# A change to a kernel

A Trainium2 kernel in Tile. Each change is traced through the code before it is run; then its result is given, and at the end why.

## The inputs

From the reference program:

~~~python
D_MODEL = 1024
BATCH = 1
SEQ = 256
DEPTH = 2
HEAD_DIM = 64
N_RET_HEADS = 6
N_ATTN_HEADS = 6
N_GMLP_GROUPS = 4
GMLP_GROUP_DIM = 64
RET_WIDTH = N_RET_HEADS * HEAD_DIM
ATTN_WIDTH = N_ATTN_HEADS * HEAD_DIM
GMLP_WIDTH = N_GMLP_GROUPS * GMLP_GROUP_DIM
MIX_WIDTH = RET_WIDTH + ATTN_WIDTH + GMLP_WIDTH
IN_PROJ_WIDTH = 4 * RET_WIDTH + 3 * ATTN_WIDTH + 2 * GMLP_WIDTH
RET_CHUNK = 128
GMLP_CHUNK = 128
DILATED_PATTERNS = ((128, 1), (512, 4), (2048, 16))
ROPE_THETA = 10000.0
FFN_HIDDEN = ((8 * D_MODEL + 3 * 256 - 1) // (3 * 256)) * 256
EPS = 1e-6
DEPTH_2 = 1
GRID_W = 64
CTX_LEN = 256
SSD_EXPAND = 2
D_INNER = SSD_EXPAND * D_MODEL
SSD_HEADDIM = 64
SSD_HEADS = D_INNER // SSD_HEADDIM
SSD_GROUPS = 4
SSD_STATE = 128
SSD_CONV = 5
SSD_CHUNK = 128
D_BC = SSD_GROUPS * SSD_STATE
D_XBC = D_INNER + 2 * D_BC
POOL_WINDOWS = (2, 4, 8, 16)
POOL_WIDTH = D_MODEL
POOL_GROUPS = len(POOL_WINDOWS)
POOL_GROUP_DIM = POOL_WIDTH // POOL_GROUPS
MOE_GROUPS = 4
def setup_inputs(seed=0):
    out = dict(first_inputs(seed))
    for name, value in second_inputs(seed + 1).items():
        if name != "x":
            out[name + "_2"] = value
    return out
def setup_inputs(seed=0):
    import zlib
    import numpy as np
    out = dict(_drawn_inputs(seed))
    spreads = {}
    factors = {'ctx_2': 8.0,
     'c_ctx_2': 8.0,
     'b_gate_2': 6.802,
     'conv_b_2': 57.187,
     'd_skip_2': 64.0,
     'ssd_norm_g_2': 5.235,
     'ln2_b_2': 2.971,
     'b_router_group_2': 20.561,
     'b_router_expert_2': 8.0}
    for name, (base, spread) in spreads.items():
        noise = np.random.default_rng([zlib.crc32(name.encode()), seed]).standard_normal(out[name].shape)
        drawn = base * np.exp(spread * noise) if base else spread * noise
        out[name] = __import__('jax').numpy.asarray(drawn.astype(out[name].dtype))
    for name, factor in factors.items():
        out[name] = (out[name] * factor).astype(out[name].dtype)
    return out
~~~

## The kernel

This version passes the check below. Parts that the changes do not touch are left out, as marked.

~~~python
import math
from contextlib import ExitStack
import numpy as np
import concourse.bass as bass
import concourse.tile as tile
from concourse import mybir
F32 = mybir.dt.float32
F32R = mybir.dt.float32r
I32 = mybir.dt.int32
AF = mybir.ActivationFunctionType
OP = mybir.AluOpType
AX = mybir.AxisListType
PSUM = bass.MemoryType.PSUM
P = 128
S = 256
# ... lines 16 to 23 left out
ALPHA = 2.0 ** 0.25
# ... lines 25 to 46 left out
V_CB = 160
# ... lines 48 to 68 left out
def consts():
# ... lines 70 to 76 left out
    t = np.arange(S)[:, None]
    s = np.arange(S)[None, :]
# ... lines 79 to 87 left out
    for h in range(NH):
        g = 1.0 - 2.0 ** (-5.0 - h)
        d = np.arange(S)[None, :] - p[:, None]
        dm[:, h] = np.where(d >= 0, g ** np.maximum(d, 0), 0.0) * 0.125
    pm = np.zeros((S, 4, S), np.float64)
    r, q = np.arange(S) // 64, np.arange(S) % 64
    for g, k in enumerate((2, 4, 8, 16)):
# ... lines 95 to 99 left out
        pm[:, g, :] = (w - np.eye(S)).T
    return {
        "cst": c,
        "dmask": np.concatenate([dm.reshape(P, NH * 256), ab], 1).astype(np.float32),
        "pmat": np.ascontiguousarray(pm.reshape(2, P, 4, S).transpose(1, 0, 2, 3)).reshape(P, 2048).astype(np.float32),
    }
def prep(inputs):
# ... lines 107 to 116 left out
    za = np.stack([np.stack([kpn(w_in[l][:, c:c + 384], 4, 384)[0] for _, c in Z_CHUNKS]) for l in range(DEPTH)])
# ... lines 118 to 139 left out
    o["vr"] = np.ascontiguousarray(wr.reshape(8, P, 36).transpose(1, 0, 2)).reshape(P, 288)
    o["ctxT"] = np.ascontiguousarray(a["ctx_2"][0].T.reshape(8, P, S).transpose(1, 0, 2)).reshape(P, 2048)
# ... lines 142 to 163 left out
Z_INDEX = {n: i for i, (n, _) in enumerate(Z_CHUNKS)}
class Task:
    def __init__(self, gen):
        self.gen, self.due, self.after, self.done = gen, 0.0, None, False
# ... lines 168 to 177 left out
class Emit:
    def __init__(self, ctx, tc, A, out):
# ... lines 180 to 185 left out
        self.per = ec(tc.tile_pool(name="per", bufs=1))
# ... lines 187 to 194 left out
        self.pr = ec(tc.tile_pool(name="pr", bufs=1))
        self.mw = ec(tc.tile_pool(name="mw", bufs=1))
# ... lines 197 to 199 left out
        per, pr = self.per, self.pr
        self.x = [per.tile([P, D], F32, name=f"x{t}") for t in range(2)]
        self.cp = per.tile([P, C_N - C_ID], F32, name="cp")
        self.ident, self.io64, self.io8 = (self.cp[:, a - C_ID:b - C_ID]
# ... lines 204 to 215 left out
        self.vr = pr.tile([P, 288], F32, name="vr")
# ... lines 217 to 251 left out
    def mm(self, out, l, r, start=True, stop=True, cost=1.0):
        self.nc.tensor.matmul(out, l, r, start=start, stop=stop)
        n = 1
        for v in out.shape[1:]:
            n *= v
        self.clk += cost * max(n, 64) * (1 if r.dtype == F32R else 4) / 2400.0
    def tr(self, out, src, ident=None):
        self.nc.tensor.transpose(out, src, self.ident if ident is None else ident)
        self.clk += 0.21
    def mm3(self, ps, lh, ll, rh, rl, first, last):
        self.mm(ps, lh, rh, first, False)
        self.mm(ps, lh, rl, False, False)
        self.mm(ps, ll, rh, False, last)
# ... lines 265 to 284 left out
    def pump(self):
# ... lines 286 to 289 left out
        while self.nsp < NSPL:
# ... lines 291 to 305 left out
            self.nc.scalar.activation(hi, s, AF.Copy)
# ... lines 307 to 337 left out
    def ps(self, pool):
        self.n += 1
        return pool.tile([P, 512], F32, tag=pool.name, name=f"{pool.name}{self.n}_{self.ph}")
    def pA(self):
        return self.ps(self.pa)
    def pB(self):
        return self.ps(self.pb)
    def pT(self):
        return self.ps(self.pt)
    def a4(self, name, dt=F32):
        self.n += 1
        return self.ar.tile([P, 1024], dt, tag="a4", name=f"{name}_{self.n}")
    def b4(self, name):
        self.n += 1
        return self.ar2.tile([P, 1024], F32, tag="b4", name=f"{name}_{self.n}")
    def m(self, n=512, dt=F32):
        self.n += 1
        return self.mp.tile([P, 512], dt, tag="m", name=f"m_{self.n}")[:, :n]
# ... lines 356 to 359 left out
    def quarter(self, name, dt=F32R):
        return self.a4(name, dt).rearrange("p (k s) -> p k s", k=4)
    def pair(self, name):
        return Pair([self.quarter(name + "h"), self.quarter(name + "h")],
                    [self.quarter(name + "l"), self.quarter(name + "l")])
    def split(self, src, hi, lo):
        self.nc.scalar.activation(hi, src, AF.Copy)
        self.nc.vector.tensor_tensor(lo, src, hi.bitcast(F32), op=OP.subtract)
    def rstd(self, out, ssq, scale, eps, n):
        self.nc.vector.tensor_scalar(out, ssq, scale, eps, op0=OP.mult, op1=OP.add)
# ... lines 370 to 379 left out
    def natural(self, X, ps, key, n, kh, first, last):
        for i in range(2):
            hi, lo = self.half(key, i)
            for t in range(2):
                sl = slice(t * P, (t + 1) * P)
                for k in range(2):
                    kk = 4 * kh + 2 * i + k
                    c = slice(k * n, (k + 1) * n)
                    self.mm3(ps[t], X.h(kk)[:, sl], X.l(kk)[:, sl], hi[:, c], lo[:, c],
                             first and i == 0 and k == 0, last and i == 1 and k == 1)
            self.done()
    def natural_last(self, X, ps, key, n, kh):
        w = [self.half(key, i) for i in range(2)]
        for t in range(2):
            sl = slice(t * P, (t + 1) * P)
            for k in range(4):
                hi, lo = w[k // 2]
                c = slice((k % 2) * n, (k % 2 + 1) * n)
                self.mm3(ps[t], X.h(4 * kh + k)[:, sl], X.l(4 * kh + k)[:, sl], hi[:, c], lo[:, c], False, k == 3)
        self.done(2)
    def columns(self, ps, key, i, xs):
        hi, lo = self.half(key, i)
        n = len(xs)
        for k, (xh, xl) in enumerate(xs):
            c = slice(k * P, (k + 1) * P)
            self.mm3(ps, hi[:, c], lo[:, c], xh, xl, k == 0, k == n - 1)
        self.done()
    def transposes(self, src, k0):
        ps = self.pT()
        for k in range(2):
            for t in range(2):
                self.tr(ps[:, k * 256 + t * P:k * 256 + (t + 1) * P], src[t][:, (k0 + k) * P:(k0 + k + 1) * P])
        return ps.rearrange("p (k s) -> p k s", k=2)
    def scaled_split(self, ps, X, o, g):
        c = [self.vec[:, g + i:g + i + 1] for i in range(2)]
        for i in range(2):
            self.nc.scalar.activation(X.h(o + i), ps[:, i], AF.Copy, scale=c[i])
        for i in range(2):
            self.nc.vector.scalar_tensor_tensor(X.l(o + i), ps[:, i], c[i], X.h(o + i).bitcast(F32), op0=OP.mult, op1=OP.subtract)
    def transpose_scaled(self, src, X, gcol, k0=0, k1=8, dst0=None):
        d = k0 if dst0 is None else dst0
        for k in range(k0, k1, 2):
            ps = self.transposes(src, k)
            self.scaled_split(ps, X, d + k - k0, gcol + k)
            yield 0.8
    def make_plan(self):
# ... lines 426 to 438 left out
        for l in range(DEPTH):
            u = 0
            for nm in Z_ORDER:
                for kh in range(2):
                    if nm == "gg":
                        w(("z", l, nm, kh), A["wzb"][l, kh])
                    else:
                        w(("z", l, nm, kh), A["wza"][l, Z_INDEX[nm], kh], 1536)
# ... lines 447 to 491 left out
    def rope_tables(self):
        nc, per = self.nc, self.pr
# ... lines 494 to 514 left out
        for off, i in ((math.pi / 2, 0), (0.0, 1)):
# ... lines 516 to 524 left out
            for j in range(2):
                nc.scalar.activation(self.cs[:, :, i, j, :], v, AF.Sin, scale=-1.0 if j == 0 and i == 1 else 1.0)
    def post_add(self, ps, g):
# ... lines 528 to 531 left out
        for n in range(2):
            sl = slice(n * 512, (n + 1) * 512)
# ... lines 534 to 538 left out
    def gain_row(self, row):
        g = self.a4("gain")
        self.nc.gpsimd.dma_start(g, self.A["rows"][row:row + 1, :].partition_broadcast(P))
        return g
    def ffn_norm(self, l, hx):
# ... lines 544 to 547 left out
        xn = [self.a4("xn"), self.a4("xn")]
# ... lines 549 to 551 left out
        yield from self.transpose_scaled(xn, hx, V_GFFN + 8 * l)
    def z_norm(self, l, hx):
        nc = self.nc
        yield from self.transpose_scaled(self.x, hx, V_GMIX + 8 * l)
# ... lines 556 to 564 left out
    def rope(self, ps, dst):
# ... lines 566 to 576 left out
        for p0, np_ in ((0, 2), (2, 1)):
            pt = self.pT()
            for p in range(np_):
                for t in range(2):
                    self.tr(pt[:, p * 256 + t * P:p * 256 + (t + 1) * P], rot[t][:, (p0 + p) * P:(p0 + p + 1) * P])
            nc.scalar.activation(dst[:, p0:p0 + np_, :], pt[:, :np_ * 256].rearrange("p (a s) -> p a s", a=np_), AF.Copy)
            yield 0.8
    def group_norm(self, dst, src, t, ng, wait):
        nc = self.nc
        m, r = self.small(t, ng), self.small(t, ng)
        sv = self.a4("sq")[:, :t * ng * 64].rearrange("p (t g d) -> p t g d", t=t, g=ng)
# ... lines 588 to 596 left out
    def weigh(self, py, j, sT, v, h):
        hs = slice(h * 64, (h + 1) * 64)
        self.mm(py[:, 0, j, :], sT[:, 0:128], v[:, 0, hs])
        self.mm(py[:, 1, j, :], sT[:, 128:256], v[:, 0, hs], True, False)
        self.mm(py[:, 1, j, :], sT[:, 256:384], v[:, 1, hs], False, True)
    def heads_bank(self):
        return self.pA().rearrange("p (t j d) -> p t j d", t=2, d=64)
    def retention(self, qT, kT, vv, tv, ry):
        nc = self.nc
        def scores(p):
            sp = [self.pB(), self.pB()]
            for a, e, k in ((0, 256, 0), (256, 384, 1)):
                for i in range(2):
                    b = 64 * i
                    self.mm(sp[i][:, a:e], kT[b:b + 64, p, k * P:(k + 1) * P], qT[b:b + 64, p, k * P:256], cost=0.5)
# ... lines 612 to 624 left out
        py = None
        for p in range(3):
# ... lines 627 to 633 left out
            if p > 0:
                h0, nh = (0, 4) if p == 1 else (4, 2)
                for t in range(2):
                    nc.scalar.activation(ry[:, t, h0:h0 + nh, :], py[:, t, 0:nh, :], AF.Copy)
        yield 1.0
        yield from self.group_norm(ry, ry, 2, NH, (1.0, 1.5))
    def attention(self, qT, kT, v, tv, Y):
        nc = self.nc
        mx, den = self.small(2, NH), self.small(2, NH)
        def scores(p):
            sp = [self.pB(), self.pB()]
            for a, e, q in ((0, 128, 0), (128, 384, 1)):
                for i in range(2):
                    b = 64 * i
                    self.mm(sp[i][:, a:e], qT[b:b + 64, p, q * P:(q + 1) * P], kT[b:b + 64, p, 0:e - a], cost=0.5)
            cur = []
            for i in range(2):
                h = 2 * p + i
                s = self.m(384)
                for t, a, e in ((0, 0, 128), (1, 128, 384)):
                    nc.vector.tensor_tensor_reduce(out=s[:, a:e], in0=sp[i][:, a:e], in1=self.ab[:, a:e],
                                                   scale=0.125, scalar=-3e38, op0=OP.add, op1=OP.max,
# ... lines 656 to 659 left out
        def exps(cur):
            for s, h in cur:
                for t, a, e in ((0, 0, 128), (1, 128, 384)):
                    nc.scalar.activation(s[:, a:e], s[:, a:e], AF.Exp, bias=mx[:, t, h:h + 1],
# ... lines 664 to 667 left out
        def turn(s):
            tp = self.pT()
            for i in range(3):
                self.tr(tp[:, i * P:(i + 1) * P], s[:, i * P:(i + 1) * P])
            pT = self.m(384)
            nc.vector.tensor_copy(pT, tp[:, :384])
            return pT
        cur = scores(0)
        yield 1.2
        py = None
        for p in range(3):
# ... lines 679 to 691 left out
            for pT, h in pts:
                self.weigh(py, h % 4, pT, v, h)
            cur = nxt
            if p > 0:
                h0, nh = (0, 4) if p == 1 else (4, 2)
                for t in range(2):
                    nc.vector.tensor_tensor(Y[t][:, Y_ATT + h0 * 64:Y_ATT + (h0 + nh) * 64].rearrange("p (h d) -> p h d", h=nh),
                                            py[:, t, 0:nh, :], den[:, t, h0:h0 + nh, None].to_broadcast([P, nh, 64]), op=OP.mult)
            yield 0.5
    def gmlp(self, l, ps, Y):
# ... lines 702 to 705 left out
        for t in range(2):
            nc.scalar.activation(gv[:, t].rearrange("p g d -> p (g d)"), ps[t][:, 256:512], AF.Gelu_apprx_tanh,
                                 scale=self.rs[:, t:t + 1])
            nc.scalar.activation(u[:, t, :], ps[t][:, 0:256], AF.Gelu_apprx_tanh, scale=self.rs[:, t:t + 1])
# ... lines 710 to 712 left out
        pm = self.pT()
        for g in range(4):
            self.mm(pm[:, g * 128:(g + 1) * 128], self.wsT[:, (l * 4 + g) * P:(l * 4 + g + 1) * P],
# ... lines 716 to 724 left out
    def layer(self, l):
        nc = self.nc
        self.ph = "z%d" % l
        hx = self.hx
        Y = [self.a4("Y"), self.a4("Y")]
# ... lines 730 to 733 left out
        def y_front():
            yield ta
            yield tg
            yx.hi.append(self.quarter("yh"))
            yx.lo.append(self.quarter("yl"))
            for k0 in (0, 2):
                ps = self.transposes(Y, k0)
                self.split(ps, *yx.two(k0))
                yield 0.5
        def y_back():
            yield tr
# ... lines 745 to 748 left out
            yx.hi.append(self.quarter("yh"))
            yx.lo.append(self.quarter("yl"))
            for k0 in (4, 6):
                ps = self.transposes(Y, k0)
                self.split(ps, *yx.two(k0))
                yield 0.5
        for nm in Z_ORDER:
            n = 512 if nm == "gg" else 384
            ps = [self.pA()[:, :n], self.pA()[:, :n]]
            for kh in range(2):
                self.natural(hx, ps, ("z", l, nm, kh), n, kh, kh == 0, kh == 1)
# ... lines 760 to 762 left out
            if nm[1] in "qk":
                qk[nm] = self.a4(nm)[:, :768].rearrange("p (a s) -> p a s", a=3)
                tq[nm] = self.spawn(self.rope(ps, qk[nm]))
            elif nm[1] == "v":
                vv[nm] = self.a4(nm)[:, :768].rearrange("p (t d) -> p t d", t=2)
                for t in range(2):
                    nc.scalar.activation(vv[nm][:, t, :], ps[t], AF.Copy, scale=self.rs[:, t:t + 1])
            elif nm == "gg":
                tg = self.spawn(self.gmlp(l, ps, Y))
            else:
                srg, th = [self.m(384), self.m(384)], [self.m(384), self.m(384)]
                for t in range(2):
                    nc.scalar.activation(th[t], ps[t], AF.Tanh, scale=self.rsh[:, t:t + 1])
                    nc.scalar.activation(srg[t], ps[t], AF.Copy, scale=self.rsh[:, t:t + 1])
                for t in range(2):
                    nc.vector.scalar_tensor_tensor(srg[t], th[t], 1.0, srg[t], op0=OP.add, op1=OP.mult)
            if nm == "av":
# ... lines 780 to 783 left out
            if nm == "rk":
                ry = self.a4("ry")[:, :768].rearrange("p (t h d) -> p t h d", t=2, h=NH)
# ... lines 786 to 790 left out
                tr = self.spawn(ret())
            if nm == "rv":
# ... lines 793 to 798 left out
        po = [[None] * 2 for _ in range(2)]
        for n in range(2):
            for t in range(2):
                po[t][n] = self.pA()
            self.natural(yx, [po[0][n], po[1][n]], ("wo", l, n, 0), 512, 0, True, False)
        self.join(tb)
        self.natural(yx, [po[0][0], po[1][0]], ("wo", l, 0, 1), 512, 1, False, True)
        self.natural_last(yx, [po[0][1], po[1][1]], ("wo", l, 1, 1), 512, 1)
# ... lines 807 to 810 left out
        hx = self.pair("h")
        def chain():
            yield from self.post_add(po, g)
            yield from self.ffn_norm(l, hx)
# ... lines 815 to 818 left out
        pf = [[self.pA() for _ in range(2)] for _ in range(2)]
        def down(jj, last=False):
# ... lines 821 to 823 left out
            for a in range(2):
                if not last:
                    w = {a: self.half(key, a)}
                for b in range(2):
                    t, kt = (a, b) if last else (b, a)
                    sl = slice(t * P, (t + 1) * P)
                    (fh, fl), (wh, wl), k = fs[2 * jj + kt], w[kt], 2 * jj + kt
                    for n in range(2):
                        c = slice(n * 512, (n + 1) * 512)
# ... lines 833 to 839 left out
        xs = [(hx.h(k), hx.l(k)) for k in range(8)]
        for j in range(NJ):
            pg, pu = self.pB()[:, :256], self.pB()[:, :256]
            self.columns(pg, ("wgu", l, j), 0, xs)
            f = self.m()
            nc.scalar.activation(f[:, 0:256], pg, AF.Tanh, scale=0.5)
# ... lines 846 to 857 left out
    def start(self):
        nc, A = self.nc, self.A
        self.hx = self.pair("h")
        self.ada_start()
        self.join(self.spawn(self.transpose_scaled(self.x, self.hx, V_GMIX)))
# ... lines 863 to 873 left out
        nc.scalar.dma_start(self.vr, A["vr"])
# ... lines 875 to 882 left out
    def first_block(self):
        for l in range(DEPTH):
            pf, g = self.layer(l)
            self.hx = self.pair("h")
            def chain():
                yield from self.post_add(pf, g)
                if l + 1 < DEPTH:
                    yield from self.z_norm(l + 1, self.hx)
                else:
                    yield from self.mix_input(self.hx)
# ... lines 893 to 897 left out
    def ada_start(self):
        nc, A, per = self.nc, self.A, self.pr
# ... lines 900 to 903 left out
        for i in range(2):
            c = self.vec[:, V_C + 8 * i:V_C + 8 * i + 8]
            nc.scalar.activation(th, c, AF.Tanh, scale=0.5)
# ... lines 907 to 915 left out
    def ada_step(self):
# ... lines 917 to 919 left out
        ps = self.pT()
        for j in range(4):
            self.mm(ps[32 * j:32 * j + 32, :], self.csil[:, k, :], raw[:, j * 512:(j + 1) * 512], cost=0.25)
        self.raw_done()
        nc.vector.tensor_tensor(self.modrow, self.modrow, ps, op=OP.add)
# ... lines 925 to 938 left out
    def mod_columns(self, modrow):
        nc = self.nc
        yield 1.5
        for t in range(4):
            pt = self.pT()
            self.tr(pt[:, :P], modrow[:, t * P:(t + 1) * P])
# ... lines 945 to 948 left out
    def dt_a(self, X, raw, dt, a):
        nc = self.nc
        ps = self.pT()
        for t in range(2):
            sl = slice(t * P, (t + 1) * P)
            for k in range(8):
                for i, h in enumerate((X.h(k), X.l(k))):
                    self.mm(ps[:, t * 64:(t + 1) * 64], h[:, sl].bitcast(F32), raw[:, k * 64:(k + 1) * 64],
# ... lines 957 to 965 left out
        nc.scalar.activation(e, e, AF.Exp, scale=-1.0)
# ... lines 967 to 977 left out
    def conv_start(self, ps, ct):
        b = self.m()
        self.nc.scalar.activation(b[:, 0:256], ps, AF.Copy)
        self.nc.scalar.activation(b[:, 256:512], ps, AF.Identity, scale=self.vec[:, V_CW + ct * 5 + 2:V_CW + ct * 5 + 3],
                                  bias=self.vec[:, V_CB + ct:V_CB + ct + 1])
        return b
    def conv_rest(self, b, ct, dst=None, wait=YC):
        nc = self.nc
        u, acc = b[:, 0:256], b[:, 256:512]
        for k in (0, 1, 3, 4):
            d = k - 2
            o0, o1 = max(0, -d), S - max(0, d)
# ... lines 990 to 994 left out
        nc.vector.scalar_tensor_tensor(acc if dst is None else dst, u, 1.0, acc, op0=OP.add, op1=OP.mult)
# ... lines 996 to 1005 left out
    def ctx_prep(self):
# ... lines 1007 to 1028 left out
        ps = self.pT()
        for t in range(2):
            o = ps[:, t * 64:t * 64 + 32]
            self.mm(o, self.cst[:, C_SF:C_SF + P], a[:, t, 0:32], True, t == 1)
            if t == 0:
                self.mm(o, self.ones, a[:, 1, 0:32], False, True)
            o = ps[:, t * 64 + 32:t * 64 + 64]
            self.mm(o, self.cst[:, C_SB:C_SB + P], a[:, t, 32:64], True, t == 0)
            if t == 1:
                self.mm(o, self.ones, a[:, 0, 32:64], False, True)
        nc.scalar.activation(self.cwt, ps[:, :128].rearrange("p (t h) -> p t h", t=2), AF.Exp)
        nc.vector.tensor_tensor(self.cwt, self.cwt, dt, op=OP.mult)
    def ctx_unit(self, u):
        for i in range(2):
            ps = self.pB()[:, :256]
            self.columns(ps, ("cx", u), i, self.cxs)
            self.cq.append((2 * u + i, self.conv_start(ps, 2 * u + i)))
    def ctx_rows(self):
        nc = self.nc
        while sum(self.cn.values()) < 20:
# ... lines 1049 to 1053 left out
            pt = self.pT()
            for t in range(2):
                self.tr(pt[:, t * P:(t + 1) * P], xT[:, t * P:(t + 1) * P])
            pv = pt[:, :256].rearrange("p (t c) -> p t c", t=2)
            if ct >= 16:
                nc.scalar.activation(self.cbn[:, :, ct - 16, :], pv, AF.Copy)
            else:
# ... lines 1061 to 1066 left out
                st = self.pT()
                for t in range(2):
                    self.mm(st[:, :256], self.cbn[:, t, ct // 4, :], xw[:, t].rearrange("p d h e -> p (d h e)"), t == 0, t == 1)
                so = self.m(256)
                nc.scalar.activation(so, st[:, :256], AF.Copy)
# ... lines 1072 to 1074 left out
    def mix_input(self, hx):
        nc = self.nc
        mT = self.modT[:, 0].rearrange("p j t -> p (j t)")
        for k0 in range(0, 8, 2):
            ps = self.transposes(self.x, k0)
            tv = self.m().rearrange("p (k s) -> p k s", k=2)
            for k in range(2):
                o = k0 + k
                nc.vector.tensor_scalar(tv[:, k, :], ps[:, k, :], mT[:, 8 + o:9 + o], mT[:, o:o + 1], op0=OP.mult, op1=OP.add)
            self.split(tv, *hx.two(k0))
            yield 1.0
    def ssd_prep(self):
        nc, cst = self.nc, self.cst
        tl = self.a4("ssd")
# ... lines 1089 to 1091 left out
        yield from self.dt_a(self.hx, self.raw("vdt"), dt, a)
        yield 9.0
        ps = self.pT()
        for c in range(2):
            self.mm(ps[:, c * 64:c * 64 + 32], cst[:, C_UF:C_UF + P], a[:, c, 0:32])
            self.mm(ps[:, c * 64 + 32:c * 64 + 64], cst[:, C_UB:C_UB + P], a[:, c, 32:64])
        self.mm(ps[:, 128:160], cst[:, C_SF:C_SF + P], a[:, 0, 0:32])
        self.mm(ps[:, 160:192], cst[:, C_SB:C_SB + P], a[:, 1, 32:64])
        self.mm(ps[:, 192:224], self.ones, a[:, 0, 0:32])
        self.mm(ps[:, 224:256], self.ones, a[:, 1, 32:64])
# ... lines 1102 to 1104 left out
    def ssd(self, g, tx):
# ... lines 1106 to 1119 left out
        s0 = self.a4("s0").rearrange("p (d x) -> p d x", d=2)
# ... lines 1121 to 1123 left out
        def decays(i):
            c, q = divmod(i, 2)
            L[i] = [m(), m()]
            for d, mk in enumerate((C_UF, C_UB)):
# ... lines 1128 to 1133 left out
        ps = self.pT()
        for t in range(2):
            self.tr(ps[:, t * P:(t + 1) * P], BT[:, g, t * P:(t + 1) * P])
        for c in range(2):
            cs = slice(c * P, (c + 1) * P)
            self.mm(ps[:, 256 + c * P:256 + (c + 1) * P], BT[:, g, cs], CT[:, g, cs])
        bc = self.a4("bncb")
        bn = bc[:, 0:256].rearrange("p (t n) -> p t n", t=2)
        cb = bc[:, 256:768].rearrange("p (c i n) -> p c i n", c=2, i=2)
        nc.scalar.activation(bc[:, 0:256], ps[:, 0:256], AF.Copy)
        for i, o in enumerate((C_UF, C_UB)):
# ... lines 1145 to 1152 left out
        s1 = self.a4("s1").rearrange("p (d x) -> p d x", d=2)
        xt = [m(), m()]
        for d in range(2):
            o = 128 + 32 * d + h0
            nc.gpsimd.tensor_tensor(v8(xt[d]), v8(xs[:, d]), hb(ex[:, o:o + 8]), op=OP.mult)
        E, M = {}, {}
        def seg(i):
            pl = self.pB()
            for d, stn in enumerate((C_SF, C_SB)):
                self.mm(pl, cst[:, stn:stn + P], L[i][d], d == 0, d == 1)
            del L[i]
            E[i] = m()
            nc.scalar.activation(E[i], pl, AF.Exp)
# ... lines 1166 to 1171 left out
        def heads(i, py):
            c, q = divmod(i, 2)
            for h in range(4):
                hs = slice((4 * q + h) * 64, (4 * q + h + 1) * 64)
                for j in range(2):
                    self.mm(py[:, hs], M[i][j][:, h * P:(h + 1) * P], xd[j][:, c * 512 + hs.start:c * 512 + hs.stop], j == 0, j == 1)
            del M[i]
        def cross(c, d):
            cs = slice(c * P, (c + 1) * P)
            po = self.pA()
            self.mm(po, CT[:, g, cs], (s0 if c == d else s1)[:, d])
            tmp = m()
            o = c * 64 + d * 32 + h0
            nc.vector.tensor_tensor(v8(tmp), v8(po), hb(ex[:, o:o + 8]), op=OP.mult)
# ... lines 1186 to 1201 left out
        py = self.pA()
# ... lines 1203 to 1207 left out
        for d in range(2):
            pst = self.pA()
            self.mm(pst, bn[:, d, :], xt[d])
# ... lines 1211 to 1221 left out
        py = self.pA()
# ... lines 1223 to 1237 left out
    def mix(self):
        nc, A, m = self.nc, self.A, self.m
        hx = self.hx
        xs8 = [(hx.h(k), hx.l(k)) for k in range(8)]
# ... lines 1242 to 1248 left out
        def xbc(u):
            for i in range(2):
                ct = 2 * u + i
                ps = self.pB()[:, :256]
                self.columns(ps, ("vb" if u >= 8 else "vx", u), i, xs8)
                def rows(ct, b):
# ... lines 1255 to 1259 left out
                    pt = self.pT()
                    for t in range(2):
                        self.tr(pt[:, t * P:(t + 1) * P], xT[:, t * P:(t + 1) * P])
                    nc.scalar.activation(self.xs[ct // 4][:, :, (ct % 4) * P:(ct % 4 + 1) * P],
                                         pt[:, :256].rearrange("p (t c) -> p t c", t=2), AF.Copy)
                tx[ct] = self.spawn(rows(ct, self.conv_start(ps, ct)))
        def xs_group(g):
            self.ph = "xs"
            self.xs[g] = self.a4("xs").rearrange("p (t d) -> p t d", t=2)
            for u in (2 * g, 2 * g + 1):
                xbc(u)
        def z_group(g):
            self.ph = "zz"
            pz = [self.pA(), self.pA()]
            for kh in range(2):
                self.natural(hx, pz, ("vz", g, kh), 512, kh, kh == 0, kh == 1)
            yz = self.a4("yz")
            self.yz[g] = [yz[:, t * 512:(t + 1) * 512] for t in range(2)]
            def gate():
                for t in range(2):
                    nc.scalar.activation(self.yz[g][t], pz[t], AF.Tanh, scale=0.5)
# ... lines 1281 to 1296 left out
        for n in range(2):
            pu = [self.pA(), self.pA()]
            for kh in range(2):
                self.natural(hx, pu, ("vu", n, kh), 512, kh, kh == 0, kh == 1)
            us[n] = self.a4("u").rearrange("p (t d) -> p t d", t=2)
            for t in range(2):
                nc.scalar.activation(us[n][:, t, :], pu[t], AF.Copy)
# ... lines 1304 to 1307 left out
        def pooled(g):
            fr = ph[g] = self.m(dt=F32R), self.m(dt=F32R)
            pp = self.pT()
            for cc in range(2):
                for s in range(2):
                    o = (g % 2) * 256 + cc * P
                    self.mm(pp[:, cc * S:(cc + 1) * S], us[g // 2][:, s, o:o + P], pm[:, s, g, :], s == 0, s == 1)
            self.split(pp, fr[0], fr[1])
        def pool_out(g, w):
            pp = self.pA()
            for i in range(2):
                for k in range(2):
                    c = slice(((2 * g + k) % 4) * 256 + i * P, ((2 * g + k) % 4) * 256 + (i + 1) * P)
                    self.mm3(pp[:, i * S:(i + 1) * S], w[0][:, c], w[1][:, c], ph[g][0][:, k * S:(k + 1) * S],
                             ph[g][1][:, k * S:(k + 1) * S], k == 0, k == 1)
# ... lines 1323 to 1329 left out
        sga, pb = ([self.b4(n).rearrange("p (k s) -> p k s", k=4) for _ in range(2)] for n in ("sga", "pb"))
        ya = Pair([], [])
        R = self.pr.tile([P, S], F32, name="R")
        def ya_steps():
            for g in range(4):
                yield self.tssd[g]
                yield 1.0
                ya.hi.append(self.quarter("ah"))
                ya.lo.append(self.quarter("al"))
# ... lines 1339 to 1345 left out
            dg = m(S)
            for t in range(2):
                nc.vector.tensor_scalar(dg[:, t * P:(t + 1) * P], self.ident, s1[:, t:t + 1], None, op0=OP.mult)
            yield 6.0
            ps = self.pT()
            self.mm(ps[:, :S], self.ones, dg)
            nc.scalar.activation(R, ps[:, :S], AF.Copy)
# ... lines 1353 to 1357 left out
        for j in range(8):
            sl = [sga[j // 4][:, j % 4, :], pb[j // 4][:, j % 4, :]]
            for g in range(2):
                pg = self.pB()[:, :S]
                self.columns(pg, ("vg", j), g, xs8)
                b = V_BG + 8 * g + j
                nc.scalar.activation(sl[g], pg, AF.Tanh, scale=0.5, bias=self.vec[:, b:b + 1])
# ... lines 1365 to 1371 left out
            if j in VBB_AT:
                for i in range(2):
                    jj = 2 * VBB_AT.index(j) + i
                    pr = self.pB()[:, :S]
# ... lines 1376 to 1382 left out
        for j in range(8):
            if j in BR_A:
                self.prefetch()
            pr = self.pB()[:, :S]
            for i in range(2):
                hi, lo = self.half(("vba", j), i)
                for k in range(8):
                    kk = 8 * i + k
                    c = slice(k * P, (k + 1) * P)
                    self.mm3(pr, hi[:, c], lo[:, c], ya.h(kk), ya.l(kk), kk == 0, kk == 15)
# ... lines 1393 to 1397 left out
            nc.scalar.activation(mx.h(j), s, AF.Copy, scale=0.5)
# ... lines 1399 to 1401 left out
        self.ln1 = self.b4("lng"), self.b4("lnb")
        for i in range(2):
            nc.gpsimd.dma_start(self.ln1[i], self.A["rows"][4 + i:5 + i, :].partition_broadcast(P))
        ax, po = {}, [[self.pA() for _ in range(2)] for _ in range(2)]
        for t in range(2):
            for n in range(2):
                xv = self.x[t][:, n * 512:(n + 1) * 512]
                hi, lo = ax[t, n] = self.m(dt=F32R), self.m(dt=F32R)
                nc.scalar.activation(hi, xv, AF.Copy, scale=ALPHA)
                nc.vector.scalar_tensor_tensor(lo, xv, ALPHA, hi.bitcast(F32), op0=OP.mult, op1=OP.subtract)
        idr = self.m(P, F32R)
        nc.scalar.activation(idr, self.ident, AF.Copy)
        for n in range(2):
            self.natural(mx, [po[0][n], po[1][n]], ("vo", n, 0), 512, 0, True, False)
        for t in range(2):
            for n in range(2):
                for v in ax[t, n]:
                    self.mm(po[t][n], idr, v, False, False)
        w = [self.half(("vo", n, 1), i) for n in range(2) for i in range(2)]
        for t in range(2):
            sl = slice(t * P, (t + 1) * P)
            for n in range(2):
                for k in range(4):
                    hi, lo = w[2 * n + k // 2]
                    c = slice((k % 2) * 512, (k % 2 + 1) * 512)
                    self.mm3(po[t][n], mx.h(4 + k)[:, sl], mx.l(4 + k)[:, sl], hi[:, c], lo[:, c], False, k == 3)
        self.done(4)
        self.prefetch(NSPL)
        return po
    def expert_columns(self):
        nc, vr = self.nc, self.vr
        md = self.m(P)
        for i, (r, j) in enumerate(((2, 0), (1, 2))):
            nc.gpsimd.dma_start(md[8 * i:8 * i + 8], self.md_dram[r, j:j + 2, :].rearrange("j (k p) -> (j k) p", p=P))
        yield 8.0
        pt = self.pT()
        self.tr(pt[:, :16], md[0:16], self.ident[0:16, 0:16])
# ... lines 1439 to 1447 left out
        pt = self.pT()
        for k in range(8):
            self.mm(pt[:, :36], bb[k // 4][:, (k % 4) * P:(k % 4 + 1) * P], vr[:, k * 36:(k + 1) * 36], k == 0, k == 7)
        b = self.rsm[:, R_BR:R_BR + 36]
        nc.vector.tensor_tensor(b, b, pt[:, :36], op=OP.add)
        v3 = vr.rearrange("p (k e) -> p k e", e=36)
        nc.vector.tensor_tensor(v3, v3, self.G2[:, :, None].to_broadcast([P, 8, 36]), op=OP.mult)
        self.sbr, self.onr = (self.pr.tile([P, P], F32R, name=n) for n in ("sbr", "onr"))
        nc.scalar.activation(self.sbr, self.cst[:, C_SB:C_SB + P], AF.Copy)
        nc.scalar.activation(self.onr, self.ones, AF.Copy)
    def rsqrt_stats(self, src, neg=True):
        nc = self.nc
        st, mv, nm = self.small(2, 6), self.small(2), self.small(1)
        for n in range(2):
            nc.vector.bn_stats(st[:, n, :], src[n])
        nc.vector.bn_aggr(mv, st)
        m, r = mv[:, 0:1], mv[:, 1:2]
        nc.vector.tensor_scalar(r, r, EPS2, None, op0=OP.add)
        if neg:
            nc.vector.tensor_scalar(m, m, -1.0, None, op0=OP.mult)
        nc.gpsimd.tensor_tensor(r, r, self.neg_half[:, 0:1], op=OP.pow)
        if not neg:
            return m, r
        nc.gpsimd.tensor_tensor(nm, m, r, op=OP.mult)
        return nm, r
    def expert_input(self, po):
        nc = self.nc
# ... lines 1475 to 1500 stand in the diff
        self.prefetch(RING_B)
        self.route(pl)
    def route(self, ps):
        nc, m = self.nc, self.m
        tt, stt, red = nc.vector.tensor_tensor, nc.vector.scalar_tensor_tensor, nc.vector.tensor_reduce
        p3 = ps[:, :72].rearrange("p (t e) -> p t e", t=2)
        br = self.rsm[:, None, R_BR:R_BR + 36]
        gl, el = self.small(2, 4), m(64)
        tt(el.rearrange("p (t e) -> p t e", t=2), p3[:, :, 4:36], br[:, :, 4:36].to_broadcast([P, 2, 32]), op=OP.add)
        tt(gl, p3[:, :, 0:4], br[:, :, 0:4].to_broadcast([P, 2, 4]), op=OP.add)
        el = el.rearrange("p (r e) -> p r e", e=8)
        v = [self.small(8), self.small(8)]
        o = [m(64).rearrange("p (r e) -> p r e", e=8) for _ in range(2)]
        c, b = m(64).rearrange("p (r e) -> p r e", e=8), self.small(8)
        io = self.io8[:, None, :].to_broadcast([P, 8, 8])
        gmx, cg, bg, og = self.small(2), self.small(2, 4), self.small(2), self.small(2, 4)
        io4 = self.io8[:, None, 0:4].to_broadcast([P, 2, 4])
        group = [lambda: red(gmx, gl, axis=AX.X, op=OP.max),
                 lambda: tt(cg, gl, gmx[:, :, None].to_broadcast([P, 2, 4]), op=OP.is_equal),
                 lambda: stt(cg, cg, -64.0, io4, op0=OP.mult, op1=OP.add),
                 lambda: red(bg, cg, axis=AX.X, op=OP.min),
                 lambda: tt(og, cg, bg[:, :, None].to_broadcast([P, 2, 4]), op=OP.is_equal)]
        for i in range(2):
            bc = [x[:, :, None].to_broadcast([P, 8, 8]) for x in (v[i], b)]
            for f in (lambda: red(v[i], el, axis=AX.X, op=OP.max),
                      lambda: tt(c, el, bc[0], op=OP.is_equal),
                      lambda: stt(c, c, -64.0, io, op0=OP.mult, op1=OP.add),
                      lambda: red(b, c, axis=AX.X, op=OP.min),
                      lambda: tt(o[i], c, bc[1], op=OP.is_equal)):
                f()
                if group:
                    group.pop(0)()
            if i == 0:
                stt(el, o[0], -3e38, el, op0=OP.mult, op1=OP.add)
        G, posm = (self.mw.tile([P, 2, 32], F32, name=n) for n in ("G", "posm"))
        A_ = self.mw.tile([P, 2, 32], F32R, name="Asg")
        r8 = [t.rearrange("p t (g e) -> p (t g) e", e=8) for t in (G, A_)]
        ogb = og.rearrange("p t g -> p (t g)")[:, :, None].to_broadcast([P, 8, 8])
        tt(c, o[0], o[1], op=OP.add)
        tt(r8[1], c, ogb, op=OP.mult)
        nc.vector.tensor_scalar(posm, A_.bitcast(F32), -1e6, 1e6, op0=OP.mult, op1=OP.add)
        ps = self.pT()
        self.mm(ps[:, 0:32], self.sbr, A_[:, 0])
        self.mm(ps[:, 32:64], self.sbr, A_[:, 1], True, False)
        self.mm(ps[:, 32:64], self.onr, A_[:, 0], False, True)
        pn = self.pB()
        self.mm(pn[:, 0:32], self.onr, A_[:, 0], True, False)
# ... lines 1548 to 1554 stand in the diff
        tt(d8, v[1].rearrange("p (t g) -> p t g", t=2), v[0].rearrange("p (t g) -> p t g", t=2), op=OP.subtract)
        tt(d8, d8, og, op=OP.mult)
        red(w2, d8, axis=AX.X, op=OP.add)
        nc.scalar.activation(w2, w2, AF.Exp)
        red(pg, ge, axis=AX.X, op=OP.add)
        nc.vector.tensor_scalar(w1, w2, 1.0, None, op0=OP.add)
        tt(w1, w1, pg, op=OP.mult)
        nc.vector.reciprocal(w1, w1)
        tt(w2, w2, w1, op=OP.mult)
        for oi, w in zip(o, (w1, w2)):
            ww = self.small(2, 4)
            tt(ww, og, w[:, :, None].to_broadcast([P, 2, 4]), op=OP.mult)
            tt(oi, oi, ww.rearrange("p t g -> p (t g)")[:, :, None].to_broadcast([P, 8, 8]), op=OP.mult)
        tt(r8[0], o[0], o[1], op=OP.add)
        mx = self.small(1)
# ... lines 1570 to 1581 stand in the diff
        self.rr = 0
        self.moe_plan = [(nm, e, hf) for e0 in range(0, NE, 2)
                         for nms in (("weg", "weu"), ("wed",)) for hf in range(2) for nm in nms for e in (e0, e0 + 1)]
        self.im = 0
        self.moe_q = []
    def prefetch(self, n=1):
        for _ in range(n):
            nm, e, hf = self.moe_plan[self.im]
            self.im += 1
            self.moe_q.append(self.fetch(self.A[nm][e, hf]))
    def weights(self):
        if not self.moe_q:
            self.prefetch()
        return self.moe_q.pop(0)
    def fetch(self, src):
        self.n += 1
        pools = self.ring[self.rr % len(self.ring)]
        self.rr += 1
        if len(pools) == 1:
            w = self.rawp.tile([P, 2048], F32, tag="raw", name=f"w_{self.n}")
            self.nc.sync.dma_start(w, src)
            return [w[:, k * 512:(k + 1) * 512] for k in range(4)]
        r = []
        for i, (pool, tag) in enumerate(pools):
            w = pool.tile([P, 1024], F32, tag=tag, name=f"w_{self.n}_{i}")
            self.nc.sync.dma_start(w, src[:, i * 1024:(i + 1) * 1024])
            r += [w[:, :512], w[:, 512:]]
        return r
    def slots_input(self):
        t = [self.b4("xg").rearrange("p (k s) -> p k s", k=4) for _ in range(2)]
        return lambda k: t[k // 4][:, k % 4, :]
    def channels(self, dst, src, k):
        g, b = self.G2[:, k:k + 1], self.B2[:, k:k + 1]
        if k // 2 % 2:
            self.nc.vector.tensor_scalar(dst, src, g, b, op0=OP.mult, op1=OP.add)
        else:
            self.nc.scalar.activation(dst, src, AF.Identity, scale=g, bias=b)
# ... lines 1619 to 1625 stand in the diff
                    py = self.pA()
                    sl = slice(n * 512, (n + 1) * 512)
                    for i in range(2):
                        nc.tensor.matmul(py, QT[:, t * P:(t + 1) * P], ye[n][i], start=i == 0, stop=i == 1)
# ... lines 1630 to 1650 stand in the diff
                QT = m(S, F32R)
                pq = self.pT()
                for t in range(2):
                    nc.tensor.transpose(pq[:, t * P:(t + 1) * P], Q[:, t, qs].bitcast(F32), self.ident)
                nc.scalar.activation(QT, pq[:, :S], AF.Copy)
                pgs = self.pT()
                for t in range(2):
                    nc.tensor.matmul(pgs[:, 0:2], Q[:, t, qs].bitcast(F32), G[:, t, e0:e0 + 2], start=t == 0, stop=t == 1)
                gs = self.small(1)
                for i in range(2):
                    nc.scalar.activation(gs[64 * i:64 * i + 64], pgs[64 * i:64 * i + 64, i:i + 1], AF.Copy)
                pg, pu = self.pB(), self.pB()
                for hf in range(2):
                    for nm, pp in (("weg", pg), ("weu", pu)):
                        w = [self.weights() for i in range(2)]
                        for k in range(4):
                            kk = 4 * hf + k
                            for i in range(2):
                                nc.tensor.matmul(pp[64 * i:64 * i + 64, :], xg(kk)[:, pr * P + 64 * i:pr * P + 64 * i + 64],
                                                 w[i][k], start=kk == 0, stop=kk == 7)
                wd = [[self.weights() for i in range(2)] for hf in range(2)]
# ... lines 1672 to 1678 left out
                pt = self.pT()
                for k in range(4):
                    nc.tensor.transpose(pt[:, k * P:(k + 1) * P], f[:, k * P:(k + 1) * P], self.ident)
                fT = m()
                nc.scalar.activation(fT, pt, AF.Copy)
# ... lines 1684 to 1698 left out
        for t in range(2):
            m_, r = self.rsqrt_stats([self.x[t][:, n * 512:(n + 1) * 512] for n in range(2)], False)
            for n in range(2):
                c = slice(n * 512, (n + 1) * 512)
# ... lines 1703 to 1706 left out
    def overflow(self):
        nc, A, tc, m = self.nc, self.A, self.tc, self.m
        nh, nl, G, posm, mxc = self.nh, self.nl, self.G, self.posm, self.mxc
        n = nc.values_load(mxc[0:1, 0:1], min_val=0, max_val=S)
        io = self.io64
        for r in range(1, S // CAP):
            with tc.If(n > CAP * r):
                ev = self.mw.tile([P, 1], F32, name=f"ev{r}")
                nc.vector.memset(ev, -1.0)
                with tc.For_i(0, NE, 1) as e:
# ... lines 1717 to 1722 left out
                    Q = m(P).rearrange("p (t s) -> p t s", t=2)
                    for t in range(2):
                        for src, dst in ((posm, pc), (G, gc)):
# ... lines 1726 to 1728 left out
                        nc.vector.tensor_scalar(Q[:, t], io, float(CAP * r), pc[:, t:t + 1], op0=OP.add, op1=OP.is_equal)
                    xg = self.slots_input()
                    ps = self.pT()
                    for k in range(8):
                        kb = slice(k * P, (k + 1) * P)
                        for i, (hx, t) in enumerate(((nh, 0), (nl, 0), (nh, 1), (nl, 1))):
                            nc.tensor.matmul(ps[:, k * 64:(k + 1) * 64], hx[t][:, kb].bitcast(F32), Q[:, t], start=i == 0, stop=i == 3)
                    for k in range(8):
                        self.channels(xg(k)[:, 0:64], ps[:, k * 64:(k + 1) * 64], k)
                    QT = m(S)
                    pq = self.pT()
                    for t in range(2):
                        nc.tensor.transpose(pq[0:64, t * P:(t + 1) * P], Q[:, t], self.ident)
                    nc.vector.tensor_copy(QT[0:64], pq[0:64, :S])
                    pgs = self.pT()
                    for t in range(2):
                        nc.tensor.matmul(pgs[0:64, 0:1], Q[:, t], gc[:, t:t + 1], start=t == 0, stop=t == 1)
                    gs = self.small(1)
                    nc.vector.tensor_copy(gs[0:64], pgs[0:64, 0:1])
                    pg, pu = self.pB(), self.pB()
                    for nm, pp in (("weg", pg), ("weu", pu)):
                        for hf in range(2):
                            w = self.fetch(A[nm][bass.ds(e, 1), hf].rearrange("a p n -> p (a n)"))
                            for k in range(4):
                                kk = 4 * hf + k
                                nc.tensor.matmul(pp[0:64, :], xg(kk)[:, 0:64], w[k],
                                                 start=kk == 0, stop=kk == 7)
# ... lines 1756 to 1758 left out
                    pt = self.pT()
                    for k in range(4):
                        nc.tensor.transpose(pt[:, k * 64:(k + 1) * 64], f[0:64, k * P:(k + 1) * P], self.ident[0:64, 0:64])
                    fT = m(S)
                    nc.vector.tensor_copy(fT, pt[:, :S])
                    pd = [self.pA(), self.pA()]
                    for hf in range(2):
                        w = self.fetch(A["wed"][bass.ds(e, 1), hf].rearrange("a p n -> p (a n)"))
                        for k in range(2):
                            kk = 2 * hf + k
                            for j in range(2):
                                nc.tensor.matmul(pd[j][0:64, :], fT[:, kk * 64:(kk + 1) * 64],
                                                 w[2 * k + j], start=kk == 0, stop=kk == 3)
                    for j in range(2):
                        sl = slice(j * 512, (j + 1) * 512)
# ... lines 1774 to 1789 left out
def kernel(**inputs):
# ... lines 1791 to 1798 left out
    out = nc.dram_tensor("out_0_dram", (S, D), F32, kind="ExternalOutput").ap()
# ... lines 1800 to 1802 left out
    return r.results[0]["out_0_dram"].reshape(1, S, D)
~~~

## The check

Each version is built for the chip and then run in the instruction-level simulator with its race detector on. The run must end, and the outputs must be finite and agree with the reference within bounds. A version can fail by a data race, a semaphore race, a deadlock, NaN or inf, wrong values, a read of memory that it has not written, or a refusal by the build. The simulator fills memory that was never written with NaN and refuses most reads of bytes that still belong to an earlier tile. Tile gives a tile its slot at its first write; tiles of one tag take their slots in the order in which the code first writes them, while other ready work may be reordered; a deadlock over slots is found when the kernel is built. The race detector takes semaphore waits and drains, with what follows from them, as order. Queue order serves between TensorE's matmuls and transposes, except in the row-tile case below; on another engine it does not order a compute instruction's write after an earlier compute instruction's read, whatever the distance. It also counts as data races, when nothing orders them, two engines on one PSUM bank and 32-partition quadrant, reads included; two matmuls from different row tiles of one tiling mode into one bank and quadrant; and two Pool instructions in which different Q7 cores both read or both write the same 16 partitions, the cores being counted from each operand's start partition. A wait on an engine's compute instruction covers its earlier compute instructions. Most reads of SBUF or PSUM bytes last written under another tensor's name are refused, padding included.

## Change 1, to the kernel above

~~~diff
--- before.py
+++ after.py
@@ -1475,26 +1475,35 @@
         self.ph = "pre"
         self.gm = self.b4("gm2")
         self.mod_row(self.gm, 5 * D)
-        yT = [self.a4("yT").rearrange("p (k s) -> p k s", k=8) for _ in range(2)]
+        yT = [self.quarter("yT", F32) for _ in range(2)]
         self.nh, self.nl = ([self.a4(n, F32R) for _ in range(2)] for n in ("yh", "yl"))
         x = self.x
         c = [slice(n * 512, (n + 1) * 512) for n in range(2)]
+        lT, fold = self.m(S), self.m(36)
+        nc.gpsimd.memset(lT, 0.0)
+        nc.gpsimd.tensor_tensor(fold, self.ident[:, 0:36], self.ident[:, 64:100], op=OP.add)
         sc = [self.rsqrt_stats(po[t]) for t in range(2)]
-        pl = self.pB()
-        def router(t, k0, k1):
-            for k in range(k0, k1):
-                self.mm(pl[:, t * 36:(t + 1) * 36], yT[t][:, k, :], self.vr[:, k * 36:(k + 1) * 36], k == 0, k == 7)
+        def by_channel(t, q):
+            ps = self.pT()
+            for k in range(4):
+                self.tr(ps[:, k * P:(k + 1) * P], x[t][:, (4 * q + k) * P:(4 * q + k + 1) * P])
+            nc.scalar.activation(yT[q][:, :, t * P:(t + 1) * P], ps.rearrange("p (k s) -> p k s", k=4), AF.Copy)
         for t in range(2):
             nm, r = sc[t]
-            for n in range(2):
-                nc.scalar.activation(x[t][:, c[n]], po[t][n], AF.Identity, scale=r, bias=nm)
+            nc.scalar.activation(x[t][:, c[0]], po[t][0], AF.Identity, scale=r, bias=nm)
+            nc.vector.tensor_scalar(x[t][:, c[1]], po[t][1], r, nm, op0=OP.mult, op1=OP.add)
             for q in range(2):
-                ps = self.pT()
-                for k in range(4):
-                    self.tr(ps[:, k * P:(k + 1) * P], x[t][:, (4 * q + k) * P:(4 * q + k + 1) * P])
-                nc.scalar.activation(yT[t][:, 4 * q:4 * q + 4, :], ps.rearrange("p (k s) -> p k s", k=4), AF.Copy)
-            router(0, 4 * t, 4 * t + 4)
-        router(1, 0, 8)
+                by_channel(t, q)
+        pl = self.pB()[:, :S]
+        for k in range(4):
+            for i in range(2):
+                kk = 2 * k + i
+                self.mm(pl[64 * i:64 * i + 36], self.vr[:, kk * 36:(kk + 1) * 36], yT[kk // 4][:, kk % 4, :], k == 0, k == 3, cost=0.5)
+        for i in range(2):
+            nc.vector.tensor_copy(lT[64 * i:64 * i + 36], pl[64 * i:64 * i + 36])
+        pl = self.pB()
+        for t in range(2):
+            self.mm(pl[:, t * 36:(t + 1) * 36], lT[:100, t * P:(t + 1) * P], fold[:100])
         for t in range(2):
             nc.scalar.activation(self.nh[t], x[t], AF.Copy)
             nc.gpsimd.tensor_tensor(self.nl[t], x[t], self.nh[t].bitcast(F32), op=OP.subtract)
@@ -1548,7 +1557,8 @@
         self.mm(pn[:, 0:32], self.onr, A_[:, 1], False, True)
         tt(posm, posm, ps[:, :64].rearrange("p (t e) -> p t e", t=2), op=OP.add)
         self.G, self.posm = G, posm
-        self.Q0 = self.slots(0)
+        Q = self.slots(0)
+        self.first = Q, self.gather(Q)
         ge, pg, w1, w2, d8 = self.small(2, 4), self.small(2), self.small(2), self.small(2), self.small(2, 4)
         tt(ge, gl, gmx[:, :, None].to_broadcast([P, 2, 4]), op=OP.subtract)
         nc.scalar.activation(ge, ge, AF.Exp)
@@ -1570,12 +1580,26 @@
         red(mx, pn[:, 0:32], axis=AX.X, op=OP.max)
         self.mxc = self.mw.tile([P, 1], I32, name="mxc")
         nc.vector.tensor_copy(self.mxc, mx)
+        for x in self.x:
+            stt(x, x, ALPHA, self.ln1[0], op0=OP.mult, op1=OP.mult)
+            stt(x, self.ln1[1], ALPHA, x, op0=OP.mult, op1=OP.add)
     def slots(self, q):
         Q = self.m(dt=F32R).rearrange("p (t s) -> p t s", t=2)
         for t in range(2):
             self.nc.vector.tensor_tensor(Q[:, t].rearrange("p (e s) -> p e s", e=4), self.io64[:, None, :].to_broadcast([P, 4, 64]),
                                          self.posm[:, t, 4 * q:4 * q + 4, None].to_broadcast([P, 4, 64]), op=OP.is_equal)
         return Q
+    def gather(self, Q):
+        xg = self.slots_input()
+        for k0 in range(0, 8, 2):
+            ps = self.pT()
+            for k in range(2):
+                kb = slice((k0 + k) * P, (k0 + k + 1) * P)
+                for i, (y, t) in enumerate(((self.nh, 0), (self.nl, 0), (self.nh, 1), (self.nl, 1))):
+                    self.nc.tensor.matmul(ps[:, k * S:(k + 1) * S], y[t][:, kb], Q[:, t], start=i == 0, stop=i == 3)
+            for k in range(2):
+                self.channels(xg(k0 + k), ps[:, k * S:(k + 1) * S], k0 + k)
+        return xg
     def start_experts(self):
         a, hl = (self.ar, "a4"), ((self.hip, "hi"), (self.lop, "lo"))
         self.ring = [(a, a)] * RING_A + [(self.rawp,)] * RING + [hl] * NSPL + [(a, a)] * RING_B
@@ -1619,7 +1643,7 @@
     def moe(self):
         nc, A, m = self.nc, self.A, self.m
         self.ph = "moe"
-        nh, nl, G = self.nh, self.nl, self.G
+        G = self.G
         def scatter(QT, ye):
             for t in range(2):
                 for n in range(2):
@@ -1630,21 +1654,11 @@
                     nc.vector.tensor_tensor(self.x[t][:, sl], self.x[t][:, sl], py, op=OP.add)
         late = None
         for q in range(8):
-            Q = self.Q0 if q == 0 else self.slots(q)
-            xg = self.slots_input()
-            for k0 in range(0, 8, 2):
-                ps = self.pT()
-                for k in range(2):
-                    o = slice(k * S, (k + 1) * S)
-                    kb = slice((k0 + k) * P, (k0 + k + 1) * P)
-                    for i, (hx, t) in enumerate(((nh, 0), (nl, 0), (nh, 1), (nl, 1))):
-                        nc.tensor.matmul(ps[:, o], hx[t][:, kb], Q[:, t], start=i == 0, stop=i == 3)
-                for k in range(2):
-                    self.channels(xg(k0 + k), ps[:, k * S:(k + 1) * S], k0 + k)
             if q == 0:
-                for xt in self.x:
-                    nc.vector.scalar_tensor_tensor(xt, xt, ALPHA, self.ln1[0], op0=OP.mult, op1=OP.mult)
-                    nc.vector.scalar_tensor_tensor(xt, self.ln1[1], ALPHA, xt, op0=OP.mult, op1=OP.add)
+                Q, xg = self.first
+            else:
+                Q = self.slots(q)
+                xg = self.gather(Q)
             for pr in range(2):
                 e0 = 4 * q + 2 * pr
                 qs = slice(pr * P, (pr + 1) * P)
~~~

### Trace

1. Hunks in order.
- `expert_input`: `yT` becomes two `[P,4,256]` F32 quarters (tag a4). `lT` and `fold` are new (tag m), both filled by GpSimd. The second half of x is normalised on VectorE. Transposes go through `by_channel`. The router becomes 8 matmuls into two partition bands of one pB bank, two copies into `lT`, then two fold matmuls into a second pB bank.
- `route`, first place: `slots(0)` is followed at once by `gather(Q)`, using b4 and pT tiles.
- `route`, end: the ALPHA and ln1 update of x moves here.
- New method `gather`: the body of the old loop.
- `moe`: takes `self.first` at q == 0, otherwise builds Q and gathers. The names nh, nl are dropped.

2. `yT` shapes and indices. `self.quarter("yT", F32)` is an a4 tile of 1024 columns viewed as k=4, s=256. For t=0, q=0 the transposes take x[0] columns 0..511 into ps columns 0..511, and the copy fills `yT[0][:, :, 0:128]`, which is 4x128 against the `k=4` view of ps. For t=1, q=1 it fills `yT[1][:, :, 128:256]` from channels 512..1023. Every byte of both quarters is written before a router matmul reads 256 tokens. The a4 count stays at two tiles before the four of `nh`, `nl`.

3. Router indices. kk = 2k+i. k=0 gives kk 0 and 1; k=2 gives 4 and 5, in `yT[1]` at slots 0 and 1; k=3 gives 6 and 7. Each channel block pairs with `self.vr[:, kk * 36:(kk + 1) * 36]`, once. Stationary is 128x36, moving 128x256, output 36x256 at partition 0 or 64. All operands are F32 in SBUF, and the output is 1 KiB of one bank.

4. Do the two interleaved groups clear each other's written bits? Group i=0 writes partitions 0..35, rounded to quadrants 0 and 1. Group i=1 writes 64..99, quadrants 2 and 3. The Trainium skill's PSUM page says a first matmul clears one bank over only the quadrants it writes, and that groups in different quadrants are independent. Both use K=128, hence one row tile and different column tiles, which may share a bank. No collision and no lost partial sum follows.

5. `lT` rows. `nc.gpsimd.memset(lT, 0.0)` writes all 128 rows and 256 columns. The copies overwrite 0..35 and 64..99, reading exactly the PSUM rows written. Would `lT[:100]` meet unwritten rows 36..63? They hold the memset's zeros under the same name. The write-after-write from GpSimd to VectorE is on one tile, so the framework's dependency orders it.

6. `fold[p,e]` = ident[p,e] + ident[p,64+e], so it is 1 at p=e and p=64+e, for e in 0..35. The ident slice 64:100 lies inside 128 columns. The fold matmul has K=100, M=128, N=36, giving token rows in `pl[:, t*36:(t+1)*36]`, and the sum of even and odd blocks is the old logit. The t=1 start clears bits in the same bank, but the t=0 group was one complete matmul, so its data stays. `route` reads `ps[:, :72]`, all written.

7. The VectorE normalisation: `tensor_scalar(x[t][:, c[1]], po[t][1], r, nm, ...)` computes po*r+nm. Its neighbour on ScalarE computes the same affine on `po[t][0]`, another pA tile, hence another bank. r and nm are `[P,1]` F32 from `rsqrt_stats`, written by GpSimd before; both scalars share a dtype. One tensor input is from PSUM, which is legal.

8. GpSimd additions. The memset and the add touch SBUF only and start at partition 0, so each core serves its own 16 partitions; neighbours on that engine (`pow`, the `nm` product, `nl`) in the printed lines start there too. The memset waits only for an older m tile, whose readers are already issued. Nothing there waits on later Pool work, so no cycle forms.

9. pB slots. The first pl is released after two copies, the second after `el` and `gl` are formed; then `pn` is written. At most two need be live, and `pg, pu = self.pB(), self.pB()` already requires two. `pn` is read by `red(mx, pn...)`, which does not depend on anything that needs its slot. This closes.

10. Early gather. `self.G, self.posm = G, posm` precedes `slots(0)`, and `nh`, `nl` were written in `expert_input`. pT: route's own ps is last read by the posm add, ahead of the gather's four tiles. Gains in `channels` come from G2, which already scaled vr; the line that writes B2 is left out, though the old gather read it too.

11. b4 slots. `lng`, `lnb`, `gm2` and two `xg` are asked for in that order, and the ln1 reads come after the gather. Could an xg tile wait on ln1 while the x update waits on xg? By data, the update needs only x's earlier readers (transposes, `nh`, `nl`) and ln1, none of which needs xg. The pool's size is left out, but the request order is that of the old q == 0 trip, and no printed b4 request is added between.

12. The moved x update. Its formula is the same, x*ALPHA*ln1[0] then plus ALPHA*ln1[1]. After it come the scatter additions, as before; `gather` reads nh and nl, not x. The loop variable x clashes with nothing later in `route`, and the earlier comprehension's x has its own scope.

13. Names in `moe`. The printed code uses Q, xg, G, and `overflow` rebinds `nh, nl` itself. Lines 1672 to 1678 and 1684 to 1698 are left out. Q and xg of q=0 are alive into its two pr trips, with five m tiles at most asked for in route before (el, o twice, c, Q), unchanged; `lT` and `fold` die at the fold matmuls.

14. Weighing: no fault was found. The riskiest new access is the K=100 read of `lT`, closed by the full memset; next are the interleaved bands, closed by quadrant separation. What remains is the unseen pool sizes and the changed summation order in the logits, a rounding-size effect. The forecast is that the version passes.

Verdict before the run: it passes the check (chance of passing: 86 in 100).

### Result

The version passed the check.

## Why change 1 passed

A near version failed with a data race:

~~~text
PsumBankConflict: PSUM bank conflict (core 0): PE WRITE(pb1415_pre_11571) and the earlier PE WRITE(pb1415_pre_11571) both use PSUM bank 5, partitions 0-31, and nothing orders them: the earlier instruction is PE instruction #6945 and engine PE is only synchronized with PE instructions through #6944. PSUM collision: two Tensor Engine matmuls from different row tiles (stationary operands at SBUF partitions 0 and 64, tiling mode 64x128) write the same PSUM bank quadrant (partitions 0-127 and 0-127) without ordering. The PE array runs different row tiles of one tiling mode concurrently; on trn2 this is NRT error 1004 (PSUM_COLLISION) at 4 or more fp32 columns per matmul and silently wrong sums at [cut]
~~~

From that version to this one:

~~~diff
--- before.py
+++ after.py
@@ -1480,4 +1480,7 @@
         x = self.x
         c = [slice(n * 512, (n + 1) * 512) for n in range(2)]
+        lT, fold = self.m(S), self.m(36)
+        nc.gpsimd.memset(lT, 0.0)
+        nc.gpsimd.tensor_tensor(fold, self.ident[:, 0:36], self.ident[:, 64:100], op=OP.add)
         sc = [self.rsqrt_stats(po[t]) for t in range(2)]
         def by_channel(t, q):
@@ -1497,12 +1500,9 @@
                 kk = 2 * k + i
                 self.mm(pl[64 * i:64 * i + 36], self.vr[:, kk * 36:(kk + 1) * 36], yT[kk // 4][:, kk % 4, :], k == 0, k == 3, cost=0.5)
-        lT = self.m(S)
         for i in range(2):
             nc.vector.tensor_copy(lT[64 * i:64 * i + 36], pl[64 * i:64 * i + 36])
         pl = self.pB()
         for t in range(2):
-            for i in range(2):
-                b = slice(64 * i, 64 * i + 36)
-                self.mm(pl[:, t * 36:(t + 1) * 36], lT[b, t * P:(t + 1) * P], self.ident[b, b], i == 0, i == 1)
+            self.mm(pl[:, t * 36:(t + 1) * 36], lT[:100, t * P:(t + 1) * P], fold[:100])
         for t in range(2):
             nc.scalar.activation(self.nh[t], x[t], AF.Copy)
~~~

The easiest place to break is the sum of the two router bands, `pl[0:36]` and `pl[64:100]`. The line that keeps it right is `self.mm(pl[:, t * 36:(t + 1) * 36], lT[:100, t * P:(t + 1) * P], fold[:100])`. One matmul per t contracts both bands, starting at partition 0 and crossing partition 64, so no second row tile writes that output.

The near version used two matmuls per t, with `b = slice(64 * i, 64 * i + 36)` for `lT` and `self.ident`, accumulating into the same columns. The message names stationary operands at partitions 0 and 64, tiling mode 64x128, one bank. The pair is likely i=0 and i=1 of one t. The rule is in the message and in the Trainium skill's PSUM page: different row tiles of one tiling mode must not write one bank and quadrant at the same time, and queue order does not serve there.

The single matmul also reads rows 36..63, which the two copies never write. `nc.gpsimd.memset(lT, 0.0)` fills them, and `fold` is zero in those rows. Without the memset they would be bytes that `lT` has not written and that still belong to an earlier tile (not run).

The first-stage bands are safe: both contract 128 partitions, so they share one row tile and differ only in column tile.

The trace in hindsight. The forecast was right. Step 6 fixes the arithmetic (K=100, M=128, N=36; ones at p=e and p=64+e), and step 5 closes rows 36..63 by the memset. Step 4 rightly puts the first stage in one row tile. The trace never asked the row-tile question of the fold matmul, which is the fault the near version shows; its shape in step 6 answers it only implicitly. Steps 7 (the dtype from `small`), 8 (which older m tile is replaced), 10 (the writer of B2), 11 and 13 (pool sizes) rested partly on left-out lines. The pass settles the build-time slot doubts of 9, 11 and 13, and shows that the changed summation order stays within the bounds; it settles nothing about the chip.

To carry over. When partial results on separate partition bands are summed on TensorE, check whether the contracting matmuls start in different row tiles yet write one PSUM bank and quadrant. If one wider matmul replaces them, check that the gap rows between the bands are written.
